# A change to a kernel

A Trainium2 kernel in raw Bass. Each change is traced through the code before it is run; then its result is given, and at the end why.

## The inputs

From the reference program:

~~~python
D_MODEL = 1024
BATCH = 1
SEQ = 256
DEPTH = 1
GRID_W = 64
CTX_LEN = 256
N_BRANCH = 3
D_BR = D_MODEL // 2
HY_ORDER = 2
HY_BANDS = 16
HY_POS_DIM = 1 + 2 * HY_BANDS
HY_FILTER_HID = 64
HY_DECAY_SLOW = 3.07
HY_DECAY_FAST = 15.35
FN_GROUPS = 4
FN_GROUP_W = D_BR // FN_GROUPS
ML_HEADS = 4
ML_HD = D_BR // ML_HEADS
ML_CHUNK = 128
ML_FGATE_LO = 3.0
ML_FGATE_HI = 6.0
P_HY = 3 * D_BR
P_FN = D_BR
P_ML = 4 * D_BR
P_MLG = 4 * ML_HEADS
P_GATE = N_BRANCH * D_MODEL
OFF_FN = P_HY
OFF_ML = OFF_FN + P_FN
OFF_MLG = OFF_ML + P_ML
OFF_GATE = OFF_MLG + P_MLG
P_TOT = OFF_GATE + P_GATE
MOE_GROUPS = 4
MOE_PER_GROUP = 4
MOE_EXPERTS = MOE_GROUPS * MOE_PER_GROUP
MOE_TOPK = 2
EXPERT_HID = D_MODEL // 4
EPS = 1e-6
DEPTH_2 = 2
HEAD_DIM = 64
D_MIX = D_MODEL
A_HEADS = (3 * D_MIX) // (8 * HEAD_DIM)
A_WIDTH = A_HEADS * HEAD_DIM
IDX_HEADS = 4
IDX_DIM = HEAD_DIM
DSA_TOPK_MAX = 256
B_HEADS = D_MIX // (4 * HEAD_DIM)
B_QK_DIM = HEAD_DIM // 2
B_WIDTH = B_HEADS * HEAD_DIM
def setup_inputs(seed=0):
    out = dict(first_inputs(seed))
    for name, value in second_inputs(seed + 1).items():
        if name != "x":
            out[name + "_2"] = value
    return out
def setup_inputs(seed=0):
    import zlib
    import numpy as np
    out = dict(_drawn_inputs(seed))
    spreads = {}
    factors = {'norm1_w': 3.059,
     'norm2_w': 5.322,
     'hy_f_freq': 3.845,
     'ml_conv_b': 8.0,
     'ml_norm_w': 5.69,
     'moe_rg_b': 8.0,
     'moe_re_b': 8.0,
     'diff_lambda_2': 3.7,
     'diff_subln_2': 8.0,
     'g_attn_2': 6.464,
     'g_ffn_2': 5.451,
     'g_final_2': 5.578}
    for name, (base, spread) in spreads.items():
        noise = np.random.default_rng([zlib.crc32(name.encode()), seed]).standard_normal(out[name].shape)
        drawn = base * np.exp(spread * noise) if base else spread * noise
        out[name] = __import__('jax').numpy.asarray(drawn.astype(out[name].dtype))
    for name, factor in factors.items():
        out[name] = (out[name] * factor).astype(out[name].dtype)
    return out
~~~

## The kernel

This version passes the check below. Parts that the changes do not touch are left out, as marked.

~~~python
import math
from contextlib import ExitStack
import concourse.bass as bass
import numpy as np
from concourse import mybir
F32 = mybir.dt.float32
I32 = mybir.dt.int32
ALU = mybir.AluOpType
ACT = mybir.ActivationFunctionType
AX = mybir.AxisListType
P = 128
T = 256
NT = T // P
D = 1024
KD = D // P
# ... lines 16 to 27 left out
A_H, B_H, C_H, HD = 6, 4, 6, 64
# ... lines 29 to 31 left out
EPS, SUB_EPS = 1e-6, 1e-5
# ... lines 33 to 66 left out
    for name, src, at, n in COLS:
# ... lines 68 to 138 left out
MERGE_ORDER = (2, 1, 0)
# ... lines 140 to 152 left out
def half_done(sem, p, half):
    name = PASSES[p]
    if half and name not in ("k", "v"):
        return sem("units_used"), USED["in1"][IN1_UNIT[name]]
    return sem("half_mm"), sum(1 + (PASSES[i] in ("k", "v")) for i in range(p)) + 1 + half
# ... lines 158 to 215 left out
for _i, (_n, _j) in enumerate(RELEASES):
# ... lines 217 to 228 left out
R_PJ, R_FM, R_SM, R_PT, R_IX, R_SEL, R_ROT = 0, 5512, 10376, 12424, 13448, 13960, 14480
R_SG, R_AT = 0, 512
R_MG, R_MA, R_MT, R_YA, R_HE, R_SE, R_ST, R_YE, R_IOTA, R_MW, R_YB, R_ROW = 0, 2048, 4096, 6144, 8192, 9728, 9920, 10944, 11968, 12096, 12288, 14400
FM_COLS = (0, 128, 256, 384, 320, 512, 640, 768, 704, 836, 964, 1092, 1220, 1604, 1732, 1860, 1988, 2116, 2244)
FM_QA, FM_KA, FM_QI, FM_KI, FM_QB, FM_KB, FM_QC, FM_KC = 0, (3, 4), 5, (7, 8), 9, 11, 13, 16
NFM = len(FM_COLS)
TURNS = {"index": (5, 9), "B": (9, 13), "A": (0, 4), "A_last": (4, 5), "C0": (13, 15), "C1": (15, 17), "C2": (17, 19)}
TURN_BANK = {"index": 4, "B": 4, "A": 6, "A_last": 7, "C0": 2, "C1": 2, "C2": 2}
def turned_count(l, name):
    return len(TURNS) * l + list(TURNS).index(name) + 1
# ... lines 239 to 244 stand in the diff
PAIRS, TILE = {4: (0, 2, 1, 3), 2: (0, 1)}, {4: 1, 2: 2}
LAM_INIT = [0.8 - 0.6 * math.exp(-0.3 * l) for l in range(2)]
def build(nc, A, blob_in, out):
    with ExitStack() as ctx:
        def sb(name, shape, dt=F32):
            return ctx.enter_context(nc.sbuf_tensor(name, shape, dt))
        sems = {}
        def sem(name):
            if name not in sems:
                sems[name] = ctx.enter_context(nc.semaphore(name))
            return sems[name]
# ... lines 256 to 260 left out
        hT = sb("hT", [P, KD, T])
# ... lines 262 to 266 left out
        subln = sb("subln", [P, 2, HD])
        lamt = sb("lamt", [P, 8])
# ... lines 269 to 279 left out
        st = sb("st", [P, 16])
# ... lines 281 to 288 left out
        dn = sb("dn", [P, 16])
        posi = sb("posi", [P, NT], I32)
        posf = sb("posf", [P, NT])
        ang = rt[:, :, :].rearrange("p b n -> p (b n)")[:, 0:96].rearrange("p (a b n) -> p a b n", a=4, b=NT)
# ... lines 293 to 301 stand in the diff
        def const(name, n=P):
            o, w = CONST[name]
            return blob[0:n, o:o + w]
        def const2(name):
            return const(name).rearrange("p (b n) -> p b n", b=NT)
        def region(off, *shape):
            n = int(np.prod(shape))
            v = arena[:, off:off + n]
            if len(shape) == 1:
                return v
            names = "abcd"[:len(shape)]
# ... lines 313 to 318 stand in the diff
                                 for n, r in (("w1", 33), ("w2", 64), ("vec", 64), ("feats", 33)))
        fa, fb, fc, fd = (region(R_FT + 256 * i, T)[0:64] for i in range(4))
        fw3 = grow[0:64, :, :].rearrange("p a n -> p (a n)")
        wmlg = grow[:, 1, 768:1024].rearrange("p (k n) -> p k n", k=KD)
# ... lines 323 to 335 left out
        xn2 = xn[:, :].rearrange("p (b n) -> p b n", b=NT)
        hTc = late[:, :].rearrange("p (k n) -> p k n", k=KD)
        all_ps = ps[:, :, :].rearrange("p b n -> p (b n)")
# ... lines 339 to 342 left out
        cells = ring[:, :, :].rearrange("p s n -> p (s n)").rearrange("p (c n) -> p c n", c=NCELL)
        DMA2 = 32
        used = sem("units_used")
# ... lines 346 to 351 stand in the diff
            return arena[:, at_:at_ + DBR]
        def sq(b, o, ri):
            at_ = R_SQ + o * 2048 + b * 1024 + ri * DBR
# ... lines 355 to 359 left out
        def _(sp):
# ... lines 361 to 365 left out
            def columns(s, src, width, of=ring, ready=full):
                dst = of[:, s, 0:KD * width].rearrange("p (k n) -> p k n", k=KD)
                for a, b in ((0, 3), (3, 6), (6, 8)):
                    sp.dma_start(dst[:, a:b, :], src[a * P:b * P, :].rearrange("(k p) n -> p k n", p=P)).then_inc(ready[s], 16)
            def chunk(s, wg, wu, wd):
                for i, w in enumerate((wg, wu)):
# ... lines 372 to 375 left out
            def straight(name, j):
# ... lines 377 to 380 left out
                elif name == "ada1":
                    columns(s, A["w_ada_2"][0, :, h], 512, quads, quad_full)
                elif name == "ada2":
                    columns(s, A["w_ada_2"][1, :, h], 512)
                elif name == "in1":
# ... lines 386 to 397 left out
            def gate_and_branch(s, j):
                k, half = MERGE_ORDER[j // 2], j % 2
                src = A["w_in"][0, :, GATE0 + (2 * k + half) * 512:GATE0 + (2 * k + half + 1) * 512]
                dst = ring[:, s, 0:4096].rearrange("p (k n) -> p k n", k=KD)
# ... lines 402 to 412 left out
            def gate_up_cell(name, step, k):
# ... lines 414 to 417 left out
                for i, (w1, w2) in enumerate(((g1, g2), (u1, u2))):
                    dst = cells[:, cell, i * width:(i + 1) * width]
# ... lines 420 to 422 left out
                    else:
                        sp.dma_start(dst, w2[job, rows, base:base + width]).then_inc(cell_full[cell], 16)
            def down_cell(name, step, m):
# ... lines 426 to 428 left out
                dst = cells[:, cell, :].rearrange("p (r n) -> p r n", r=2)
                base = 1024 * c
                for r in range(2):
# ... lines 432 to 435 left out
                    sp.dma_start(dst[:, r, :], src).then_inc(cell_full[cell], 16)
# ... lines 437 to 451 left out
            for b in range(NT):
                sp.wait_ge(sem("y_final"), b + 1)
                sp.dma_start(out[0, b * P:(b + 1) * P, :], xn2[:, b, :]).then_inc(sem("stored"), 16)
            sp.wait_ge(sem("stored"), 16 * NT)
        @block.gpsimd
        def _(pool):
# ... lines 458 to 463 left out
            pool.dma_start(rowv[:, :], A["b_in"][0, ML0 + 2 * DBR:MLG0].partition_broadcast(P)).then_inc(sem("rows_in"), 16)
            pool.dma_start(mlnw[:, :], A["ml_norm_w"][0].partition_broadcast(P)).then_inc(sem("rows_in"), 16)
            pool.dma_start(rb1[:, 0:4], A["moe_rg_b"][0].partition_broadcast(P)).then_inc(sem("rows_in"), 16)
            pool.dma_start(rb1[:, 4:20], A["moe_re_b"][0].partition_broadcast(P)).then_inc(sem("rows_in"), 16)
            pool.dma_start(rw[:, :, 0:4], A["moe_rg_w"][0].rearrange("(k p) n -> p k n", p=P)).then_inc(sem("rows_in"), 16)
            pool.dma_start(rw[:, :, 4:20], A["moe_re_w"][0].rearrange("(k p) n -> p k n", p=P)).then_inc(sem("rows_in"), 16)
            pool.dma_start(subln[:, :, :].rearrange("p a b -> p (a b)"),
                           A["diff_subln_2"].rearrange("a b -> (a b)").partition_broadcast(P)).then_inc(sem("rows_in"), 16)
            pool.dma_start(posi[:, :], A["positions_2"][0].rearrange("(b p) -> p b", p=P), allow_slow_non_contiguous=True).then_inc(sem("rows_in"), 16)
# ... lines 473 to 480 left out
            for i, name in enumerate(("moe1", "moe2")):
# ... lines 482 to 485 left out
                with pool.Else():
                    pool.wait_ge(sem(f"{name}_index"), 1)
                    pool.wait_ge(sem(f"{name}_stored"), 16 * (MOE_JOBS[name] - 1))
                    for t_ in range(picked[name]):
                        for b in range(NT):
                            dst = region((R_YA, R_YB)[t_], NT, D)[:, b, :]
# ... lines 492 to 496 left out
        def _(pe):
# ... lines 498 to 617 left out
            def piece(p, i):
# ... lines 619 to 621 left out
                src, half = source(p), i // 2
# ... lines 623 to 876 left out
            branch_of(8)
            gates_of(10)
            branch_of(9)
# ... lines 880 to 892 stand in the diff
                            last.then_inc(used, 1)
                    if b == 0:
                        last.then_inc(sem("first_rows_mm"), 1)
            def chunk_mm(s, n, first, last_, src=hT, cols=T, base=4, between=None):
# ... lines 897 to 908 left out
                for hb in range(2):
                    pe.wait_ge(sem("act_ready"), n + 1 + hb)
                    for b in range(cols // P):
                        for half in range(2):
                            o = 4096 + hb * 1024 + half * 512
                            m_ = mm(ps[:, base + 2 * b + half, :], region(R_AT, 2, T)[:, hb, b * P:(b + 1) * P],
# ... lines 915 to 918 left out
            def moe_mm(name, i):
# ... lines 920 to 925 left out
                for b in range(NT):
                    for s_ in range(b + 1):
# ... lines 928 to 972 left out
                def spread(p):
                    b, half = divmod(p, 2)
# ... lines 975 to 1052 left out
            def router(name, i):
                for r in range(2):
                    pe.wait_ge(sem("hT_high" if r else "hT_low"), 2 * TRS.index(name) + 2)
                    for g in range(4):
                        last = mm(ps[32 * g:32 * g + 32, 3, 0:T], rw[:, 4 * r + g, :], hT[:, 4 * r + g, :], start=r == 0, stop=r == 1)
# ... lines 1058 to 1064 left out
            out_proj("out1", macc)
            turn("x2")
            router("x2", 0)
            moe_mm("moe1", 0)
            for l in range(2):
# ... lines 1070 to 1076 stand in the diff
                    w, entry = IN2_COLS[j][1], PLAN[f"in2_{l}"][0][j]
                    if b == 0 and ks[0] == 0:
                        unit(entry)
                        if j >= 2:
                            pe.wait_ge(sem("pj_in"), 6 * l + j - 1)
                    for k in ks:
                        if j == 0 and b == 0:
                            hT_part(f"a{l}", k)
                        last = mm(ps[:, 2 * (j % 2) + b, 0:w], hT[:, k, b * P:(b + 1) * P], w512(entry[0], k, 0, w, w),
                                  start=k == 0, stop=k == KD - 1)
                    if b and ks[-1] == KD - 1:
                        last.then_inc(used, 1)
                whole, first, second = range(KD), range(KD // 2), range(KD // 2, KD)
                def turn_heads(name):
                    i0, i1 = TURNS[name]
                    for i in range(i0, i1):
                        for b in range(NT):
                            o = (i - i0) * T + b * P
                            last = nc.tensor.transpose(ps[:, TURN_BANK[name] + o // 512, o % 512:o % 512 + P],
                                                       pj[:, b, FM_COLS[i]:FM_COLS[i] + P], ident)
                    last.then_inc(sem("fm_mm"), 1)
                def heads_turned(name):
                    pe.wait_ge(sem("fm_in"), turned_count(l, name))
                def index_scores():
                    heads_turned("index")
                    for qb in range(NT):
                        ns = (qb + 1) * P
                        for h in range(4):
                            p0 = 64 * (h % 2)
                            last = mm(ps[:, 4 + 2 * qb + h % 2, (h // 2) * T:(h // 2) * T + ns],
                                      fm[p0:p0 + 64, FM_QI + h // 2, qb * P:(qb + 1) * P], fm[p0:p0 + 64, FM_KI[h % 2], 0:ns],
                                      start=True, stop=True)
                        last.then_inc(sem("ix_mm"), 1)
                def scores(j):
                    br, h0, n, qb = JOBS[j]
                    ns = (qb + 1) * P
                    if j:
                        pe.wait_ge(sem("masked"), jobs0 + (j if j <= 4 else j - 1))
                    for k in range(n):
                        if br == "B":
                            tile = k
                            q_, k_ = one_head[h0 // 4][:, k, :], fm[:, FM_KB + h0 // 4, :]
                        else:
                            i, tile = PAIRS[n][k], TILE[n] * k
                            h = h0 + i
                            rows = slice(64 * (h % 2), 64 * (h % 2) + 64)
                            q_ = fm[rows, (FM_QA if br == "A" else FM_QC) + h // 2, :]
                            k_ = fm[rows, FM_KA[h % 2] if br == "A" else FM_KC + h // 2, :]
                        last = mm(ps[:, SCORE_BANK[j] + tile // 2, (tile % 2) * T:(tile % 2) * T + ns],
                                  q_[:, qb * P:(qb + 1) * P], k_[:, 0:ns], start=True, stop=True)
                    last.then_inc(sem("s_mm"), 1)
                def probs_turn(j):
                    br, h0, n, qb = JOBS[j]
                    if br == "B":
                        pe.wait_ge(sem("probs"), 4 * l + j + 1)
                    else:
                        pe.wait_ge(sem("exped"), jobs0 + j + 1)
                    if j == 4:
# ... lines 1135 to 1141 stand in the diff
                def values(j):
                    br, h0, n, qb = JOBS[j]
                    pe.wait_ge(sem("pt_in"), jobs0 + j + 1)
                    if j:
                        pe.wait_ge(sem("o_in"), jobs0 + j)
                    for i in range(n // 2 if br == "B" else n):
                        v_ = {"A": O_VA, "B": O_VB + (h0 // 2 + i) * HD, "C": O_VC + (h0 + PAIRS[n][i]) * HD}[br]
                        for sbk in range(qb + 1):
                            last = mm(ps[:, OUT_BANK[j], i * HD:(i + 1) * HD], pt[:, i, sbk, :], pj[:, sbk, v_:v_ + HD],
                                      start=sbk == 0, stop=sbk == qb)
                    last.then_inc(sem("o_mm"), 1)
# ... lines 1153 to 1158 left out
                turn_heads("index")
# ... lines 1160 to 1166 left out
                turn_heads("B")
                project(3, 1, first)
                heads_turned("B")
                pe.wait_ge(sem("qb_masked"), l + 1)
                scores(0)
                project(3, 1, second)
                scores(1)
                project(4, 0, first)
                pe.wait_ge(sem("roped"), 4 * l + 3)
                turn_heads("A")
                project(4, 0, second)
                heads_turned("A")
                turn_heads("A_last")
                probs_turn(0)
                scores(2)
                project(4, 1, first)
                heads_turned("A_last")
                values(0)
                probs_turn(1)
                scores(3)
                project(4, 1, second)
                values(1)
                project(5, 0, whole)
                probs_turn(2)
                scores(4)
                project(5, 1, whole)
                values(2)
# ... lines 1194 to 1220 stand in the diff
                        ada(2, c, 2)
                        s = unit(entry)
                        chunk_mm(s, 2 * c + 2, c == 0, c == NCH - 1, between=(lambda: ada(2, NA - 1, 2)) if c == NCH - 1 else None)
            pe.wait_ge(sem("rw2_in"), 16)
# ... lines 1225 to 1227 left out
        def _(act):
            ac = nc.scalar.activation
            def sqrt_of(i, width, src, dst):
                act.wait_ge(sem("ms"), i)
                ac(dst, src, ACT.Sqrt).then_inc(sem("std"), 1)
            def row_std(src, b, at, scale=1.0):
                ac(region(R_MA, D), src[:, b, :], ACT.Square, scale=scale, accum_out=st[:, at + b:at + b + 1])
                act.drain()
                ac(st[:, at + 2 + b:at + 3 + b], st[:, at + b:at + b + 1], ACT.Sqrt, scale=1.0 / D, bias=const("eps")
                   ).then_inc(sem("row_std"), 1)
            def block_stds(c, again=False):
                ac(warm[:, :], const("ones")[:, 0:1], ACT.Sqrt)
                for b in range(NT):
                    act.wait_ge(sem("block_in"), NT * c + b + 1)
                    row_std(x, b, 0)
                    if again:
                        act.wait_ge(sem("row_scaled"), b + 1)
                        row_std(xn2, b, 8, st[:, 4 + b:5 + b])
# ... lines 1246 to 1253 left out
            def turned(n, dst, gain, shift, bank=4):
                act.wait_ge(sem("turned"), 2 * n)
                for k in range(KD // 2, KD):
                    last = ac(dst[:, k, :], ps[:, bank + k // 2, (k % 2) * T:(k % 2 + 1) * T], ACT.Identity,
                              bias=shift[:, k:k + 1], scale=gain[:, k:k + 1])
                    if k % 2:
                        last.then_inc(sem("hT_high"), 1)
            def strip_in(i):
# ... lines 1262 to 1264 left out
                ac(quads[:, s, 4096:4608], ps[:, 2, :], ACT.Copy).then_inc(sem("strip_in"), 1)
# ... lines 1266 to 1282 left out
            for b in range(NT):
                ac(region(R_EXP + 2048 * b, 2048), region(R_DEC, 2048), ACT.Exp, scale=const("tneg")[:, b:b + 1]).then_inc(sem("decay"), 1)
# ... lines 1285 to 1290 left out
            def z_in(name, half):
                p = PASSES.index(name)
                act.wait_ge(*half_done(sem, p, half))
                dst, b0 = targets[name]
# ... lines 1295 to 1297 left out
            def spectrum_in(i):
                o, ri = ((1, 0), (1, 1), (0, 0), (0, 1))[i]
                act.wait_ge(sem("spectra_mm"), i + 1)
                ac(kf[:, o, ri, :], ps[:, 6:8, :].rearrange("p b n -> p (b n)"), ACT.Copy).then_inc(sem("spectra_in"), 1)
            def ml_exp(j):
                act.wait_ge(sem("ml_w"), j + 1)
                w = xn[:, (j % 2) * 1024:(j % 2 + 1) * 1024]
                ac(w, w, ACT.Exp).then_inc(sem("ml_exp"), 1)
# ... lines 1306 to 1319 left out
            ac(srow, ps[:, 6:8, :].rearrange("p b n -> p (b n)"), ACT.Copy).then_inc(sem("filter_rows_in"), 1)
# ... lines 1321 to 1344 left out
            ac(gm, gm, ACT.Ln, bias=1.0).then_inc(sem("function_done"), 1)
            strip_in(15)
            act.wait_ge(sem("ml_cols_mm"), 1)
            ac(en[:, :].rearrange("p (b d h) -> p b d h", b=NT, d=2),
               ps[:, 4, 0:128].rearrange("p (b d x) -> p b d x", b=NT, d=2)[:, :, :, 0:NH], ACT.Exp, scale=-1.0).then_inc(sem("ml_cols"), 1)
# ... lines 1350 to 1361 left out
            def gate_sigmoid(n):
                k, half = MERGE_ORDER[n // 4], (n // 2) % 2
# ... lines 1364 to 1366 left out
                for i in range(2):
                    last = ac(sgm[:, n % 2, i, :], ps[:, 2 * (n % 2), i * T:(i + 1) * T], ACT.Sigmoid,
                              bias=col("bg", k * 8 + half * 4 + 2 * (n % 2) + i))
                last.then_inc(sem("mg_sig"), 1)
            def hyena_rows(o):
                act.wait_ge(sem("hy_t"), o + 1)
                ac(vt, ps[:, 4:6, :], ACT.Copy).then_inc(sem("hy_rows"), 1)
            act.wait_ge(sem("fnet_mm"), 1)
            ac(xn[:, :], all_ps[:, 2048:4096], ACT.Copy).then_inc(sem("fnet_in"), 1)
            gate_sigmoid(0)
            act.wait_ge(sem("fnet_mm"), 2)
            ac(z[:, ZFN:ZFN + 4, :], ps[:, 4:6, :].rearrange("p b (a n) -> p (b a) n", a=2), ACT.Copy).then_inc(sem("fnet_in"), 1)
            gate_sigmoid(1)
            act.wait_ge(sem("ml_t"), 1)
            ac(z[:, ZQ:ZQ + 4, :], ps[:, 6:8, :].rearrange("p b (a n) -> p (b a) n", a=2), ACT.Copy).then_inc(sem("ml_yT"), 1)
# ... lines 1382 to 1388 left out
            ac(lamt[:, 0:4], lamt[:, 0:4], ACT.Exp).then_inc(sem("function_done"), 1)
# ... lines 1390 to 1397 left out
            def moe_silu(name, i):
# ... lines 1399 to 1404 left out
                def he_in(j, x0):
                    act.wait_ge(sem(f"{name}_gathered"), j + 1)
                    for k in range(KD // 2, KD):
                        last = ac(he[:, j % 2, k, :], ps[:, x0 + k // 4, (k % 4) * CAP:(k % 4 + 1) * CAP], ACT.Identity,
                                  bias=mod[:, 24 + k:25 + k], scale=ga[:, 8 + k:9 + k])
# ... lines 1410 to 1441 left out
                def large_rows(rounds, s):
                    act.wait_ge(used, rounds * units + dn[s][-1][3])
                    for t_ in range(8):
                        for q in range(4):
                            last = ac(xn2[32 * (t_ % 4):32 * (t_ % 4) + 32, t_ // 4, q * 256:(q + 1) * 256],
                                      ps[32 * q:32 * q + 32, t_ // 2, (t_ % 2) * 256:(t_ % 2 + 1) * 256], ACT.Copy)
# ... lines 1448 to 1465 left out
            def router_in(i):
                act.wait_ge(sem("router_mm"), 2 * i + 1)
                ac(scores_of, ps[:, 3, 0:T], ACT.Copy).then_inc(sem("router_rows"), 1)
            act.wait_ge(sem("consts_in"), 16)
            block_stds(0)
            turned(3, hT, ga[:, 8:16], mod[:, 24:32])
            router_in(0)
            act.wait_ge(sem("rt_max"), 1)
            for b in range(NT):
                ac(rt[:, b, 24:28], rt[:, b, 0:4], ACT.Exp, bias=rt[:, b, 28:29], accum_out=rt[:, b, 29:30])
            ac(rt[:, :, 31:32], rt[:, :, 30:31], ACT.Exp).then_inc(sem("rt_exp"), 1)
            moe_silu("moe1", 0)
# ... lines 1478 to 1485 stand in the diff
                    c, w = IN2_COLS[j]
                    act.wait_ge(used, USED[f"in2_{l}"][j])
                    bank = 2 * (j % 2)
                    ac(region(R_PJ, NT, D_IN)[:, :, c:c + w], ps[:, bank:bank + 2, 0:w], ACT.Copy).then_inc(sem("pj_in"), 1)
                def heads_in(name):
                    i0, i1 = TURNS[name]
                    act.wait_ge(sem("fm_mm"), turned_count(l, name))
                    at = TURN_BANK[name] * 512
                    ac(region(R_FM, NFM * T)[:, i0 * T:i1 * T], all_ps[:, at:at + (i1 - i0) * T], ACT.Copy).then_inc(sem("fm_in"), 1)
                def exps(j):
                    _, _, n, qb = JOBS[j]
# ... lines 1497 to 1504 stand in the diff
                    heads = n // 2 if br == "B" else n
                    act.wait_ge(sem("pt_mm"), jobs0 + j + 1)
                    dst, src_ = pt[:, 0:heads * 2 * P], all_ps[:, 3072:3072 + heads * 2 * P]
                    if qb == 0:
                        dst, src_ = (t.rearrange("p (h s n) -> p h s n", s=2, n=P)[:, :, 0, :] for t in (dst, src_))
                    ac(dst, src_, ACT.Copy).then_inc(sem("pt_in"), 1)
                project_in(0)
                heads_in("index")
                project_in(1)
                for qb in range(NT):
# ... lines 1515 to 1517 left out
                    ns = (qb + 1) * P
                    src = ps[:, 4 + 2 * qb:6 + 2 * qb, :].rearrange("p b (a n) -> p (b a) n", a=2)
                    ac(region(R_SM, 4, T)[:, :, 0:ns], src[:, :, 0:ns], ACT.Relu).then_inc(sem("ix_in"), 1)
                project_in(2)
                heads_in("B")
                exps(0)
                project_in(3)
                heads_in("A")
                exps(1)
                heads_in("A_last")
                probs_in(0)
                exps(2)
                probs_in(1)
                project_in(4)
                exps(3)
# ... lines 1533 to 1549 stand in the diff
                    for c in range(NCH):
                        chunk_silu(2 * c + 2)
                    block_stds(3)
            router_in(1)
            act.wait_ge(sem("rt_max"), 2)
            ac(rt[:, :, 31:32], rt[:, :, 30:31], ACT.Exp).then_inc(sem("rt_exp"), 1)
# ... lines 1556 to 1558 left out
        def _(dve):
            v = nc.vector
            fence = dve.drain
            def bc(ap, *shape):
                return ap.to_broadcast(list(shape))
            def reduce_angle(r, a, k):
                v.tensor_scalar(k, a, 1.0 / (2 * math.pi), ROUND, ALU.mult, ALU.add)
                fence()
                v.tensor_scalar(k, k, ROUND, None, ALU.subtract)
# ... lines 1568 to 1588 left out
            def mod_in(a, u0, u1, bank):
                dve.wait_ge(used, USED[f"ada{a}"][u1 - 1])
                v.tensor_copy(modn[:, 4 * u0:4 * u1], ps[:, bank, 4 * u0:4 * u1]).then_inc(sem("mod_in"), 1)
            v.memset(cstrip[:, :, :], 0.0).then_inc(sem("cstrip_zero"), 1)
            v.memset(dn[:, :], 0.0).then_inc(sem("act_ready"), 2)
            def rstd(i, src):
# ... lines 1595 to 1597 left out
                v.tensor_scalar(st[:, 0:2], st[:, 0:2], 1.0 / D, EPS, ALU.mult, ALU.add).then_inc(sem("ms"), 1)
# ... lines 1599 to 1601 left out
            def norm_rows(i, src):
                rstd(i, src)
                for b in range(NT):
                    v.tensor_scalar(xn2[:, b, :], src[:, b, :], st[:, 4 + b:5 + b], None, ALU.mult).then_inc(sem("normed"), 1)
# ... lines 1606 to 1613 left out
            def block_rows(count, b):
# ... lines 1615 to 1617 left out
                v.tensor_scalar(xn2[:, b, :], x[:, b, :], st[:, 4 + b:5 + b], None, ALU.mult).then_inc(sem("normed"), 1)
# ... lines 1619 to 1629 left out
            v.tensor_scalar(st[:, 0:2], st[:, 0:2], 1.0 / D, EPS, ALU.mult, ALU.add).then_inc(sem("ms"), 1)
# ... lines 1631 to 1634 left out
            for b in range(NT):
                v.tensor_scalar(xn2[:, b, :], x[:, b, :], st[:, 4 + b:5 + b], None, ALU.mult).then_inc(sem("normed"), 1)
            for i, (b, o) in enumerate((b, o) for b in range(NT) for o in range(2)):
                bank = (0, 4, 6, 0)[i]
# ... lines 1639 to 1690 left out
            def o_in(b):
# ... lines 1692 to 1732 left out
            dve.wait_ge(sem("rows_in"), 16 * N_ROWS_IN)
# ... lines 1734 to 1806 left out
            for j in range(8):
# ... lines 1808 to 1813 left out
                v.tensor_tensor(w, w, all_ps[:, 3072:4096], ALU.mult).then_inc(sem("ml_p"), 1)
# ... lines 1815 to 1834 left out
            v.tensor_scalar(st[:, 0:8], st[:, 0:8], 1.0 / P, EPS, ALU.mult, ALU.add).then_inc(sem("ms"), 1)
# ... lines 1836 to 1846 left out
            def merge(n):
                half = (n // 2) % 2
# ... lines 1849 to 1861 left out
            def hyena_products(o):
# ... lines 1863 to 1873 left out
                v.tensor_tensor(yy[:, 1, :], yy[:, 1, :], flat_vt, ALU.subtract).then_inc(sem("hy_y"), 1)
# ... lines 1875 to 1907 left out
            v.tensor_copy(grow[:, :, :].rearrange("p a n -> p (a n)"), all_ps[:, 2048:4096]).then_inc(sem("gaterow_in"), 1)
# ... lines 1909 to 1933 left out
            def gate_rows(a):
# ... lines 1935 to 1939 left out
                v.tensor_copy(grow[:, :, :].rearrange("p a n -> p (a n)"), all_ps[:, 2048:4096]).then_inc(sem("gaterow_in"), 1)
# ... lines 1941 to 1945 left out
            def out_add(stage, i, count):
                dve.wait_ge(sem("first_rows_mm"), i)
                add_gated(0, 0, D, all_ps[:, 0:D], 0).then_inc(sem("block_in"), 1)
                block_rows(count, 0)
                for half in range(2):
                    dve.wait_ge(used, USED[stage][half])
# ... lines 1952 to 1987 left out
            def router1():
# ... lines 1989 to 2005 left out
                v.tensor_tensor(both(30, 1), both(33, 1), both(32, 1), ALU.subtract).then_inc(sem("rt_max"), 1)
# ... lines 2007 to 2015 left out
            def router2():
# ... lines 2017 to 2021 left out
                v.tensor_tensor(both(30, 1), both(33, 1), both(32, 1), ALU.subtract).then_inc(sem("rt_max"), 1)
# ... lines 2023 to 2032 left out
            def moe_act(name, i, between):
# ... lines 2034 to 2044 left out
                yb = region(R_YB, NT, D)
# ... lines 2046 to 2141 left out
                def rows_in():
                    dve.wait_ge(sem(f"{name}_rows"), 16 * NT * picked[name])
                    for b in range(NT):
                        v.tensor_scalar(ya[:, b, :], ya[:, b, :], roww[:, b:b + 1], None, ALU.mult)
                    fence()
                    for b in range(NT):
                        v.scalar_tensor_tensor(ya[:, b, :], yb[:, b, :], roww[:, 2 + b:3 + b], ya[:, b, :], ALU.mult, ALU.add)
                    fence()
                    for b in range(NT):
                        add_gated(b, 0, D, ya[:, b, :], 1)
                    fence()
# ... lines 2153 to 2198 left out
            def first_scaled(b):
# ... lines 2200 to 2202 left out
                v.reciprocal(st[:, 4 + b:5 + b], st[:, 2 + b:3 + b]).then_inc(sem("row_scaled"), 1)
# ... lines 2204 to 2209 left out
            def last_rows(b):
# ... lines 2211 to 2213 left out
                v.tensor_scalar(xn2[:, b, :], xn2[:, b, :], st[:, 4 + b:5 + b], None, ALU.mult).then_inc(sem("y_final"), 1)
# ... lines 2215 to 2221 left out
            for b in range(NT):
# ... lines 2223 to 2227 left out
                v.tensor_scalar(xn2[:, b, :], x[:, b, :], st[:, 12 + b:13 + b], None, ALU.mult).then_inc(sem("normed"), 1)
            for l in range(2):
# ... lines 2230 to 2232 left out
                jobs0 = len(JOBS) * l
                def rotate(units, off, heads, w, half, f):
# ... lines 2235 to 2237 left out
                    c_, s_ = (bc(t[:, :, f:f + half].unsqueeze(2), P, NT, heads, half) for t in (cosn, sinn))
# ... lines 2239 to 2251 left out
                rel = region(R_SM, 4, T)
                buf = (region(R_SM + 4 * T, 2, T), region(R_IX, 2, T))
                sc = [[buf[qb][:, i, 0:(qb + 1) * P] for i in range(2)] for qb in range(NT)]
                tops = (top[:, :], rt[:, 0, 0:8])
                for qb in range(NT):
                    ns = (qb + 1) * P
                    dve.wait_ge(sem("ix_in"), NT * l + qb + 1)
                    v.tensor_scalar(sc[qb][0], rel[:, 0, 0:ns], wix[:, qb, 0:1], None, ALU.mult)
                    for h in range(1, 4):
                        fence()
                        last = v.scalar_tensor_tensor(sc[qb][0], rel[:, PAIRS[4][h], 0:ns], wix[:, qb, h:h + 1], sc[qb][0],
# ... lines 2263 to 2265 left out
                    v.tensor_tensor(sc[qb][0], sc[qb][0], causal[:, qb, 0:ns], ALU.add)
# ... lines 2267 to 2277 left out
                for qb in range(NT):
                    ns = (qb + 1) * P
                    v.tensor_tensor(sel[:, qb, 0:ns], sc[qb][1], causal[:, qb, 0:ns], ALU.add)
                fence()
                rotate(2, O_QB, 16, 32, 4, 8)
                dve.wait_ge(sem("fm_in"), turned_count(l, "B"))
                fm = region(R_FM, NFM, T)
                for i in range(2 * B_H):
# ... lines 2286 to 2328 stand in the diff
                    src = ps[:, OUT_BANK[j], 0:heads * HD].rearrange("p (h n) -> p h n", n=HD)
# ... lines 2330 to 2372 stand in the diff
                norm_columns(5 + 2 * l, hT, ga[:, 8:16], mod[:, 24:32])
                if l == 0:
                    for c in range(NCH):
                        chunk_act(2 * c + 2)
# ... lines 2377 to 2384 left out
                    add_gated(0, 0, D, all_ps[:, 2048:2048 + D], 1).then_inc(sem("block_in"), 1)
                    dve.wait_ge(used, USED["ff"][NCH - 1])
                    add_gated(1, 0, D, all_ps[:, 2048 + D:4096], 1).then_inc(sem("block_in"), 1)
# ... lines 2388 to 2417 left out
~~~

## The check

Each version is built for the chip and then run in the instruction-level simulator with its race detector on. The run must end, and the outputs must be finite and agree with the reference within bounds. A version can fail by a data race, a semaphore race, a deadlock, NaN or inf, wrong values, a read of memory that it has not written, or a refusal by the build. The simulator fills memory that was never written with NaN and refuses most reads of bytes that still belong to an earlier tile. The race detector takes semaphore waits and drains, with what follows from them, as order. Queue order serves between TensorE's matmuls and transposes, except in the row-tile case below; on another engine it does not order a compute instruction's write after an earlier compute instruction's read, whatever the distance. It also counts as data races, when nothing orders them, two engines on one PSUM bank and 32-partition quadrant, reads included; two matmuls from different row tiles of one tiling mode into one bank and quadrant; and two Pool instructions in which different Q7 cores both read or both write the same 16 partitions, the cores being counted from each operand's start partition. A wait on an engine's compute instruction covers its earlier compute instructions. Most reads of SBUF or PSUM bytes last written under another tensor's name are refused, padding included.

## Change 1, to the kernel above

~~~diff
--- before.py
+++ after.py
@@ -239,6 +239,9 @@
 JOBS = [(br, h0, n, qb) for br, h0, n in (("B", 0, 4), ("B", 4, 4), ("A", 0, 4), ("A", 4, 2), ("C", 0, 4), ("C", 4, 2))
         for qb in range(NT)]
 SCORE_BANK = [4 if j < 4 or j % 2 == 0 else 0 for j in range(len(JOBS))]
+SM_CELL = [0, 1, 2, 0, 1, 2, 3, 0, 1, 2, 3, 0]
+SM_AT = [R_SM, R_SM + 4 * T, R_FM + 5 * T, R_FM + 9 * T]
+SM_BEFORE = [max([i for i in range(j) if SM_CELL[i] == SM_CELL[j]], default=None) for j in range(len(JOBS))]
 OUT_BANK = [7 if j < 4 else 3 for j in range(len(JOBS))]
 RMS = ("x1", "ctx", "x2", "final1", "a0", "f0", "a1", "f1", "final2")
 TRS = ("x1", "ctx", "x2", "a0", "f0", "a1", "f1")
@@ -293,9 +296,6 @@
         lamj = rt[:, 1, 0:32]
         cosn = sb("cosn", [P, NT, 12])
         sinn = sb("sinn", [P, NT, 12])
-        amx = sb("amx", [P, 2, 4])
-        asum = sb("asum", [P, 2, 4])
-        ars = sb("ars", [P, 2, 8])
         top = sb("top", [P, 8])
         wix = sb("wix", [P, NT, 4])
         ps = ctx.enter_context(nc.psum_tensor("ps", [P, 8, 512], F32))
@@ -313,6 +313,7 @@
             return v.rearrange(f"p ({' '.join(names)}) -> p {' '.join(names)}", **dict(zip(names, shape)))
         def col(name, k, n=1):
             return colv[:, COL[name] + k:COL[name] + k + n]
+        amx, asum, ars = (region(R_ROT + 768 + 16 * i, 4, 4) for i in range(3))
         ident = const("ident")
         h_flat = hT[:, :, :].rearrange("p k n -> p (k n)")
         fw1, fw2, fcol, feats = (h_flat[0:r, FILTER[n][0]:FILTER[n][0] + FILTER[n][1]]
@@ -346,6 +347,8 @@
         DMA3 = 48
         N_ROWS_IN = 8
         scores_of = region(R_ST, T)
+        def sm_of(j):
+            return region(SM_AT[SM_CELL[j]], 4, T)
         one_head = [rowv[:, :].rearrange("p (h n) -> p h n", h=4), late[:, 0:D].rearrange("p (h n) -> p h n", h=4)]
         def pq(b, o, ri):
             at_ = R_PQ[b, o] + ri * DBR
@@ -880,13 +883,15 @@
             gates_of(11)
             branch_of(10)
             branch_of(11)
-            def out_proj(name, src):
+            def out_proj(name, src, ready=None):
                 slots_ = [0, 0]
                 for b in range(NT):
                     for half, entry in enumerate(PLAN[name][0]):
                         if b == 0:
                             slots_[half] = unit(entry)
                         for k in range(KD):
+                            if ready and b == 0 and half == 0:
+                                ready(k)
                             last = mm(ps[:, 2 * b + half, :], src[:, k, b * P:(b + 1) * P], w512(slots_[half], k),
                                       start=k == 0, stop=k == KD - 1)
                         if b:
@@ -1070,7 +1075,6 @@
                 turn(f"a{l}", 4 - 4 * l)
                 pj = region(R_PJ, NT, D_IN)
                 fm = region(R_FM, NFM, T)
-                sm = region(R_SM, 2, 4, T)
                 pt = region(R_PT, 4, NT, P)
                 jobs0 = len(JOBS) * l
                 def project(j, b, ks):
@@ -1135,7 +1139,7 @@
                         pe.wait_ge(sem("o_in"), jobs0 + j)
                     for i in range(n // 2 if br == "B" else n):
                         for sbk in range(qb + 1):
-                            src = sm[:, j % 2, 2 * i if br == "B" else i, sbk * P:(sbk + 1) * P]
+                            src = sm_of(j)[:, 2 * i if br == "B" else i, sbk * P:(sbk + 1) * P]
                             o = (i * 2 + sbk) * P
                             last = nc.tensor.transpose(ps[:, 6 + o // 512, o % 512:o % 512 + P], src, ident)
                     last.then_inc(sem("pt_mm"), 1)
@@ -1194,27 +1198,44 @@
                 probs_turn(3)
                 pe.wait_ge(sem("pj_in"), 6 * (l + 1))
                 scores(5)
-                values(3)
                 pe.wait_ge(sem("roped"), 4 * l + 4)
                 turn_heads("C0")
+                values(3)
+                scores(6)
+                heads_turned("C0")
+                turn_heads("C1")
+                def turn_rows(ks, bank):
+                    for i, k in enumerate(ks):
+                        for b in range(NT):
+                            last = nc.tensor.transpose(ps[:, bank, i * T + b * P:i * T + (b + 1) * P], xn2[:, b, k * P:(k + 1) * P], ident)
+                    last.then_inc(sem("y_t"), 1)
                 for j in range(4, len(JOBS)):
                     probs_turn(j)
-                    if j + 2 < len(JOBS):
-                        if j == 6:
-                            heads_turned("C2")
-                        scores(j + 2)
+                    if j + 3 < len(JOBS) and j != 5:
+                        scores(j + 3)
                     values(j)
-                    if j < 6:
-                        heads_turned(f"C{j - 4}")
-                        turn_heads(f"C{j - 3}")
+                    if j == 4:
+                        heads_turned("C1")
+                        turn_heads("C2")
+                    elif j == 5:
+                        heads_turned("C2")
+                        scores(8)
+                    elif j == 9:
+                        turn_rows((0, 1), 2)
+                    elif j == 10:
+                        pe.wait_ge(sem("yT"), 4 * l + 1)
+                        turn_rows((2,), 2)
                 pe.wait_ge(sem("y_rows"), l + 1)
-                for k in range(KD):
-                    for b in range(NT):
-                        last = nc.tensor.transpose(ps[:, 4 + k // 2, (k % 2) * T + b * P:(k % 2) * T + (b + 1) * P],
-                                                   xn2[:, b, k * P:(k + 1) * P], ident)
-                last.then_inc(sem("y_t"), 1)
-                pe.wait_ge(sem("yT"), l + 1)
-                out_proj(f"out2_{l}", hT)
+                turn_rows((3, 4), 4)
+                pe.wait_ge(sem("o_in"), jobs0 + len(JOBS))
+                turn_rows((5, 6), 5)
+                turn_rows((7,), 1)
+                def rows_turned(k):
+                    if k in (0, 2, 3, 7):
+                        pe.wait_ge(sem("yT"), 4 * l + {0: 1, 2: 2, 3: 3, 7: 4}[k])
+                    elif k == 5:
+                        pe.wait_ge(sem("yT_late"), l + 1)
+                out_proj(f"out2_{l}", hT, rows_turned)
                 turn(f"f{l}")
                 if l == 0:
                     for c, entry in enumerate(PLAN["ff"][0]):
@@ -1478,8 +1499,6 @@
             block_stds(1, again=True)
             for l in range(2):
                 turned(4 + 2 * l, hT, ga, mod, 4 - 4 * l)
-                fm = region(R_FM, NFM, T)
-                sm = region(R_SM, 2, 4, T)
                 pt = region(R_PT, 4 * NT * P)
                 jobs0 = len(JOBS) * l
                 def project_in(j):
@@ -1497,8 +1516,8 @@
                     ns = (qb + 1) * P
                     act.wait_ge(sem("row_max"), jobs0 + j + 1)
                     for i in range(n):
-                        last = ac(sm[:, j % 2, i, 0:ns], sm[:, j % 2, i, 0:ns], ACT.Exp, bias=amx[:, j % 2, i:i + 1],
-                                  accum_out=asum[:, j % 2, i:i + 1])
+                        last = ac(sm_of(j)[:, i, 0:ns], sm_of(j)[:, i, 0:ns], ACT.Exp, bias=amx[:, j % 4, i:i + 1],
+                                  accum_out=asum[:, j % 4, i:i + 1])
                     last.then_inc(sem("exped"), 1)
                 def probs_in(j):
                     br, h0, n, qb = JOBS[j]
@@ -1533,17 +1552,27 @@
                 probs_in(2)
                 project_in(5)
                 exps(4)
+                heads_in("C0")
                 probs_in(3)
-                heads_in("C0")
-                for j in range(4, len(JOBS)):
-                    if j + 1 < len(JOBS):
-                        exps(j + 1)
+                exps(5)
+                heads_in("C1")
+                probs_in(4)
+                exps(6)
+                heads_in("C2")
+                probs_in(5)
+                def rows_in(n, ks, bank):
+                    act.wait_ge(sem("y_t"), 5 * l + n)
+                    ac(hT[:, ks[0]:ks[-1] + 1, :], ps[:, bank, 0:len(ks) * T].rearrange("p (a n) -> p a n", n=T), ACT.Copy
+                       ).then_inc(sem("yT"), 1)
+                for j in range(6, len(JOBS) - 1):
+                    exps(j + 1)
                     probs_in(j)
-                    if j < 6:
-                        heads_in(f"C{j - 3}")
+                    if j == 9:
+                        rows_in(1, (0, 1), 2)
+                rows_in(2, (2,), 2)
                 sqrt_of(4 + l, 8, st[:, 0:8], st[:, 8:16])
-                act.wait_ge(sem("y_t"), l + 1)
-                ac(hT[:, :, :], ps[:, 4:8, :].rearrange("p b (a n) -> p (b a) n", a=2), ACT.Copy).then_inc(sem("yT"), 1)
+                rows_in(3, (3, 4), 4)
+                rows_in(5, (7,), 1)
                 block_stds(2 + 2 * l)
                 turned(5 + 2 * l, hT, ga[:, 8:16], mod[:, 24:32])
                 if l == 0:
@@ -2286,43 +2315,45 @@
                     last = v.tensor_scalar(one_head[i // 4][:, i % 4, :], fm[:, FM_QB + i // 4, :], const("quarter")[:, i % 4:i % 4 + 1],
                                            None, ALU.mult)
                 last.then_inc(sem("qb_masked"), 1)
-                sm = region(R_SM, 2, 4, T)
                 def mask_scores(j):
                     br, h0, n, qb = JOBS[j]
                     ns = (qb + 1) * P
                     dve.wait_ge(sem("s_mm"), len(JOBS) * l + j + 1)
-                    if j >= 2:
-                        dve.wait_ge(sem("pt_mm"), len(JOBS) * l + j - 1)
+                    if SM_BEFORE[j] is not None:
+                        dve.wait_ge(sem("pt_mm"), len(JOBS) * l + SM_BEFORE[j] + 1)
+                    sm = sm_of(j)
                     scale = float(32 if br == "B" else HD) ** -0.5
                     mask = (sel if br == "A" else causal)[:, qb, 0:ns]
                     bank = SCORE_BANK[j]
                     s_ = ps[:, bank:bank + 2, :].rearrange("p b (a n) -> p (b a) n", a=2)
                     s_ = s_[:, 0:n, 0:ns] if br == "B" or n == 4 else s_[:, 0:4:2, 0:ns]
-                    v.scalar_tensor_tensor(sm[:, j % 2, 0:n, 0:ns], s_, scale, bc(mask.unsqueeze(1), P, n, ns), ALU.mult, ALU.add
+                    v.scalar_tensor_tensor(sm[:, 0:n, 0:ns], s_, scale, bc(mask.unsqueeze(1), P, n, ns), ALU.mult, ALU.add
                                            ).then_inc(sem("masked"), 1)
                     fence()
-                    v.tensor_reduce(amx[:, j % 2, 0:n], sm[:, j % 2, 0:n, 0:ns], AX.X, ALU.max)
-                    fence()
-                    v.tensor_scalar(amx[:, j % 2, 0:n], amx[:, j % 2, 0:n], -1.0, None, ALU.mult).then_inc(sem("row_max"), 1)
+                    v.tensor_reduce(amx[:, j % 4, 0:n], sm[:, 0:n, 0:ns], AX.X, ALU.max)
+                    fence()
+                    v.tensor_scalar(amx[:, j % 4, 0:n], amx[:, j % 4, 0:n], -1.0, None, ALU.mult).then_inc(sem("row_max"), 1)
                 def probs(j):
                     br, h0, n, qb = JOBS[j]
-                    ns = (qb + 1) * P
+                    ns, sm = (qb + 1) * P, sm_of(j)
                     fence()
                     dve.wait_ge(sem("exped"), len(JOBS) * l + j + 1)
-                    last = v.reciprocal(ars[:, j % 2, 0:n], asum[:, j % 2, 0:n])
-                    if br == "B":
-                        fence()
-                        for i in range(0, n, 2):
-                            v.tensor_scalar(sm[:, j % 2, i + 1, 0:ns], sm[:, j % 2, i + 1, 0:ns], ars[:, j % 2, i + 1:i + 2],
-                                            lamt[:, 4 + l:5 + l], ALU.mult, ALU.mult)
-                        fence()
-                        for i in range(0, n, 2):
-                            last = v.scalar_tensor_tensor(sm[:, j % 2, i, 0:ns], sm[:, j % 2, i, 0:ns], ars[:, j % 2, i:i + 1],
-                                                          sm[:, j % 2, i + 1, 0:ns], ALU.mult, ALU.subtract)
-                        last.then_inc(sem("probs"), 1)
+                    v.reciprocal(ars[:, j % 4, 0:n], asum[:, j % 4, 0:n])
+                    fence()
+                    for i in range(0, n, 2):
+                        v.tensor_scalar(sm[:, i + 1, 0:ns], sm[:, i + 1, 0:ns], ars[:, j % 4, i + 1:i + 2],
+                                        lamt[:, 4 + l:5 + l], ALU.mult, ALU.mult)
+                    fence()
+                    for i in range(0, n, 2):
+                        last = v.scalar_tensor_tensor(sm[:, i, 0:ns], sm[:, i, 0:ns], ars[:, j % 4, i:i + 1],
+                                                      sm[:, i + 1, 0:ns], ALU.mult, ALU.subtract)
+                    last.then_inc(sem("probs"), 1)
                 def outputs_in(j):
                     br, h0, n, qb = JOBS[j]
                     dve.wait_ge(sem("o_mm"), len(JOBS) * l + j + 1)
+                    if br != "B":
+                        v.reciprocal(ars[:, j % 4, 0:n], asum[:, j % 4, 0:n])
+                        fence()
                     heads = n // 2 if br == "B" else n
                     c = {"A": h0 * HD, "B": A_H * HD + h0 // 2 * HD, "C": (A_H + B_H + h0) * HD}[br]
                     dst = xn2[:, qb, c:c + heads * HD].rearrange("p (h n) -> p h n", n=HD)
@@ -2330,43 +2361,57 @@
                     if br == "B":
                         last = v.tensor_copy(dst, src)
                     elif n == 2:
-                        last = v.tensor_tensor(dst, src, bc(ars[:, j % 2, 0:n].unsqueeze(2), P, n, HD), ALU.mult)
+                        last = v.tensor_tensor(dst, src, bc(ars[:, j % 4, 0:n].unsqueeze(2), P, n, HD), ALU.mult)
                     else:
                         last = v.tensor_tensor(dst.rearrange("p (a b) n -> p b a n", a=2), src.rearrange("p (b a) n -> p b a n", b=2),
-                                               bc(ars[:, j % 2, 0:4].rearrange("p (b a) -> p b a", b=2).unsqueeze(3), P, 2, 2, HD),
+                                               bc(ars[:, j % 4, 0:4].rearrange("p (b a) -> p b a", b=2).unsqueeze(3), P, 2, 2, HD),
                                                ALU.mult)
                     last.then_inc(sem("o_in"), 1)
                 mask_scores(0)
                 rotate(4, O_QA, A_H + 1, HD, 8, 0)
-                for j in range(len(JOBS)):
-                    if j + 1 < len(JOBS):
-                        mask_scores(j + 1)
+                yb = xn2[:, :, A_H * HD:(A_H + B_H) * HD]
+                def squares_of_differential():
+                    fence()
+                    sq2 = region(R_ROT, NT, B_H * HD)
+                    v.tensor_tensor(sq2, yb, yb, ALU.mult)
+                    fence()
+                    v.tensor_reduce(st[:, 0:8], region(R_ROT, 8, HD), AX.X, ALU.add)
+                    fence()
+                    v.tensor_scalar(st[:, 0:8], st[:, 0:8], 1.0 / HD, SUB_EPS, ALU.mult, ALU.add).then_inc(sem("ms"), 1)
+                    for b in range(NT):
+                        yb_ = yb[:, b, :].rearrange("p (h n) -> p h n", n=HD)
+                        v.scalar_tensor_tensor(yb_, yb_, 1.0 - LAM_INIT[l], bc(subln[:, l, :].unsqueeze(1), P, B_H, HD),
+                                               ALU.mult, ALU.mult)
+                    fence()
+                for j in range(4):
+                    mask_scores(j + 1)
                     if j == 2:
                         rotate(5, O_QC, 2 * C_H, HD, 8, 0)
                     probs(j)
                     if j:
                         outputs_in(j - 1)
-                outputs_in(len(JOBS) - 1)
-                fence()
-                yb = xn2[:, :, A_H * HD:(A_H + B_H) * HD]
-                sq2 = region(R_SM, NT, B_H * HD)
-                v.tensor_tensor(sq2, yb, yb, ALU.mult)
-                fence()
-                v.tensor_reduce(st[:, 0:8], region(R_SM, 8, HD), AX.X, ALU.add)
-                fence()
-                v.tensor_scalar(st[:, 0:8], st[:, 0:8], 1.0 / HD, SUB_EPS, ALU.mult, ALU.add).then_inc(sem("ms"), 1)
+                mask_scores(5)
+                for j in range(4, len(JOBS) - 1):
+                    if j + 2 < len(JOBS):
+                        mask_scores(j + 2)
+                    outputs_in(j - 1)
+                    if j == 5:
+                        squares_of_differential()
+                last_job = len(JOBS) - 1
+                heads, pt = JOBS[last_job][2], region(R_PT, 4 * NT * P)
+                dve.wait_ge(sem("pt_mm"), jobs0 + len(JOBS))
+                v.tensor_copy(pt[:, 0:heads * 2 * P], all_ps[:, 3072:3072 + heads * 2 * P]).then_inc(sem("pt_in"), 1)
+                outputs_in(last_job - 1)
                 dve.wait_ge(sem("std"), 4 + l)
                 v.reciprocal(st[:, 8:16], st[:, 8:16])
                 fence()
                 for b in range(NT):
                     yb_ = yb[:, b, :].rearrange("p (h n) -> p h n", n=HD)
-                    v.tensor_tensor(yb_, yb_, bc(st[:, 8 + 4 * b:12 + 4 * b].unsqueeze(2), P, B_H, HD), ALU.mult)
-                fence()
-                for b in range(NT):
-                    yb_ = yb[:, b, :].rearrange("p (h n) -> p h n", n=HD)
-                    last = v.scalar_tensor_tensor(yb_, yb_, 1.0 - LAM_INIT[l], bc(subln[:, l, :].unsqueeze(1), P, B_H, HD),
-                                                  ALU.mult, ALU.mult)
+                    last = v.tensor_tensor(yb_, yb_, bc(st[:, 8 + 4 * b:12 + 4 * b].unsqueeze(2), P, B_H, HD), ALU.mult)
                 last.then_inc(sem("y_rows"), 1)
+                outputs_in(last_job)
+                dve.wait_ge(sem("y_t"), 5 * l + 4)
+                v.tensor_copy(hT[:, 5:7, :], ps[:, 5, :].rearrange("p (a n) -> p a n", n=T)).then_inc(sem("yT_late"), 1)
                 if l == 0:
                     ada_sum(2, 0)
                 out_add(f"out2_{l}", 2 + 2 * l, 7 + 4 * l)
~~~

### Trace

1. Hunks in order.
 - Tables: `SM_CELL`, `SM_AT`, `SM_BEFORE`. Score tiles now sit in four cells, two of them inside R_FM.
 - Tensors `amx`, `asum`, `ars` are removed and become arena views at R_ROT+768, four slots of 4.
 - `sm_of(j)` is added. `out_proj` gains a `ready` callback.
 - PE: `probs_turn` source; turns C0/C1/C2 and scores moved; `turn_rows` in banks 2, 2, 4, 5, 1; `y_t` five times a layer; waits on `yT` and `yT_late`.
 - ACT: `exps` on the new cells; heads_in/exps/probs_in reordered; four `rows_in`; the last `probs_in` dropped.
 - DVE: mask waits from `SM_BEFORE`; `probs` for B only; reciprocal moved to `outputs_in`; squares at j=5; the copy for job 11 into `pt`; `y_rows` before the last output; `hT[:, 5:7, :]` copied.

2. Cell geometry. A cell is 4*256 = 1024 columns. Cells 0 and 1 cover 10376 to 12424, ending at R_PT. Cell 2 starts at 5512+1280 and covers FM columns 5..8 (index). Cell 3 covers 9..12 (B). A uses 0..4 and C uses 13..18, so no live A or C column is touched.

3. Is cell 2 free at job 2? `mask_scores(2)` waits for `s_mm` 3, and PE issued `index_scores` before `scores(0)`. Closed. Cell 3 is first used by job 6: KB is last read by `scores(3)`, covered by `s_mm` 7. QB is last read by DVE for `one_head`, with many `fence()` calls in between. In layer 1, `heads_in("index")` waits on `fm_mm`, issued by PE long after the layer 0 `pt_mm` transposes.

4. Cell reuse. `SM_BEFORE` gives None, None, None, 0, 1, 2, None, 3, 4, 5, 6, 7. Job 7 waits for `pt_mm` 4, so PE has finished reading job 3. ACT's exp of the old job precedes that, because `probs_turn` waits on `exped`, or on `probs`, which DVE raises after `exped`.

5. Slots j % 4 of `amx`. Does DVE overwrite slot m while ACT reads job m-4? m=4 waits pt_mm for job 1, beyond job 0; m=5 waits job 2. m=6 has no pt wait, but DVE itself waited for `exped` 3 in `probs(2)`. m=7 follows `probs(3)`. m=8..11 wait on jobs 4..7 exactly. Closed.

6. Slots of `asum`. Job 4 is now read in `outputs_in(4)`, at DVE iteration 5. ACT's `exps(8)` waits `row_max` 9, raised by `mask_scores(8)` at iteration 6. Job 7 is read at iteration 8, and `mask_scores(11)` is at 9. The read itself is ordered after ACT: `exped` to PE `probs_turn(j)`, then `values(j)`, then `o_mm`. `ars` is DVE only and fences separate its reuse.

7. Does R_ROT+768 collide with rotate's scratch? Its body is left out. The largest call is 2*12*8 = 192 per temporary, and four of those are 768, which just fits. The arena width is also left out. `sq2` uses 512 columns of the same scratch, DVE only, behind a `fence()`. Nothing printed contradicts the placement.

8. Deadlock trace, entry. PE: `scores(5)` needs `masked` 4 (DVE j=2), then `roped` 4l+4 from rotate(5), also j=2. C0 is turned and `values(3)` needs `pt_in` 4. ACT reaches `probs_in(3)` after `exps(4)` (`row_max` 5, DVE j=3) and `heads_in("C0")`, which PE issued before `values(3)`. Closed. `scores(6)` needs `masked` 5, from DVE j=3.

9. Loop j=4. `probs_turn(4)` needs `exped` 5 and `o_in` 4. DVE: `mask_scores(5)` (`s_mm` 6, `pt_mm` 3), `mask_scores(6)` (`s_mm` 7), `outputs_in(3)`. All are already issued. `scores(7)` needs `masked` 6. `values(4)` needs `pt_in` 5: ACT passes `exps(5)`, `heads_in("C1")`, `probs_in(4)`. Then C2 is turned, and ACT's `exps(6)` does not depend on C2. At j=5 PE's `values(5)` needs `o_in` 5 from DVE iteration 5, whose `mask_scores(7)` needs only `s_mm` 8 and `pt_mm` 4. `scores(8)` follows `heads_turned("C2")`, so every C score has its columns.

10. Middle and end. j=7: `scores(10)` needs `masked` 9; `values(7)` needs `o_in` 7, DVE iteration 7. j=9: `values(9)`, then `turn_rows((0, 1), 2)`, `y_t` 1; ACT reads it after `probs_in(9)`. j=10: `probs_turn(10)` needs `exped` 11, and ACT's `exps(10)` precedes `rows_in(1)`. PE then waits `yT` 4l+1 and rewrites bank 2. j=11 needs `exped` 12, raised by ACT's `exps(11)`, whose `row_max` 12 comes from `mask_scores(11)` at DVE iteration 9.

11. Can `pt_in` be met by the wrong increment, now that two engines raise it? DVE raises it after `pt_mm` 12. PE issues `probs_turn(11)` only after `values(10)`, which waited for `pt_in` 11. So ACT's eleventh precedes DVE's twelfth, and the same wait protects `pt` and bank 6. Job 11 has two heads and qb=1, so 512 full columns are copied.

12. Output columns. k=0,1 are A heads 0..3 (jobs 4, 5; `o_in` 9 was waited). k=2 is A heads 4, 5 (jobs 6, 7). k=3,4 are columns 384..639, exactly B, behind `y_rows`. k=5,6 are C jobs 8, 9 and k=7 jobs 10, 11, behind `o_in` 12. Right values and order.

13. Banks. Bank 2 is drained by `heads_turned("C2")`. Banks 4 and 5 held job 10 and bank 1 job 11; both masks precede `y_rows` on DVE. ACT reads 4 while PE writes 5; DVE reads 5 while ACT reads 1. `out_proj` writes bank 1 only after half 0 waits at k=7 for `yT` 4l+4. Bank 2 needs `yT` 2, bank 3 `o_in` 12. `scores(j)` keeps one row tile per bank: in the A and C jobs, even heads in the first, odd in the second.

14. hT. `project(5, 1, whole)` precedes every `y_t` on PE, so the early `rows_in` writes do not race it. `rows_turned` waits at k = 0, 2, 3, 5, 7, covering 1, 4 and 6. Counts are 5 `y_t` and 4 `yT` a layer; l=1 waits 5..8, matching.

15. The differential norm: squares are taken at j=5, after `outputs_in(3)`. The reduction is fenced before subln scales `yb` in place. The rstd from the unscaled squares is applied later, an equivalent product. ACT's `sqrt_of` follows `rows_in(2)`, whose `y_t` does not wait on `std`, so no cycle forms. `probs` is raised four times a layer, as 4*l+j+1 expects.

16. Weighing. No fault appears in the printed lines. The riskiest access is the shared `pt_in` with DVE's write of `pt` and read of bank 6, closed by `dve.wait_ge(sem("pt_mm"), jobs0 + len(JOBS))` after `values(10)`. The remaining doubt is the unseen scratch and arena extent of step 7. The forecast is that the version passes.

Verdict before the run: it passes the check (chance of passing: 86 in 100).

### Result

The version passed the check. It also gave the right result on a Trainium2 chip.

## Why change 1 passed

A near version failed with a data race:

~~~text
PsumBankConflict: PSUM bank conflict (core 0): Activation READ(ps) and the earlier PE WRITE(ps) both use PSUM bank 0, partitions 0-31, and nothing orders them: the earlier instruction is PE instruction #2856 and engine Activation is only synchronized with PE instructions through #2851.
Prior Instruction I-7827 :  PE Matmult out=[dt.float32@ps_set:[[4096, 128], [1, 512]]] in=[dt.float32@ring_set+14336:[[18432, 128], [1, 512]], dt.float32@hT_set+1024:[[2048, 128], [1, 128]]] start_tensor_calc=False stop_tensor_calc=False tile_size=(128, 128) tile_position=(0, 0) 
[cut]
~~~

From that version to this one:

~~~diff
--- before.py
+++ after.py
@@ -1230,5 +1230,5 @@
                 pe.wait_ge(sem("o_in"), jobs0 + len(JOBS))
                 turn_rows((5, 6), 5)
-                turn_rows((7,), 0)
+                turn_rows((7,), 1)
                 def rows_turned(k):
                     if k in (0, 2, 3, 7):
@@ -1573,5 +1573,5 @@
                 sqrt_of(4 + l, 8, st[:, 0:8], st[:, 8:16])
                 rows_in(3, (3, 4), 4)
-                rows_in(5, (7,), 0)
+                rows_in(5, (7,), 1)
                 block_stds(2 + 2 * l)
                 turned(5 + 2 * l, hT, ga[:, 8:16], mod[:, 24:32])
~~~

The easiest place to break was the last row turn. `turn_rows((7,), 1)` puts two transposes into bank 1, and ACT empties them with `rows_in(5, (7,), 1)`. PE goes straight on into `out_proj`, whose first group (`b == 0`, `half == 0`) writes bank 0 from k = 0. `rows_turned` waits for `yT` 4l+4, ACT's copy of these rows, only at k = 7. Seven matmuls, k = 0 to 6, are therefore issued into bank 0 before that wait. Bank 1 is first written by half 1, after k = 7 of half 0, so the wait covers it.

The near version used bank 0 in both calls. Its message pairs an ACT read of `ps` with a PE matmul into bank 0. The matmul has `start_tensor_calc=False stop_tensor_calc=False`, so it is neither k = 0 nor k = 7: one of the matmuls ahead of the wait. The ACT read is likely `rows_in(5, (7,), 0)`; the message does not print that instruction in full.

The deciding rule is the check's: two engines on one bank and 32-partition quadrant, with nothing ordering them, is a data race. The Trainium skill's PSUM page gives the same rule and calls it a hardware error, `PSUM_COLLISION`. This version passed the check and gave the right result on a chip; no chip run of the near version is shown.

The trace in hindsight. The forecast was right. Step 13 decided it: "`out_proj` writes bank 1 only after half 0 waits at k=7 for `yT` 4l+4", the very order the near version lacked. Step 16 ranked the shared `pt_in` as riskiest; that closure holds, but the run points at bank 1. Recounted: `SM_BEFORE`, five `y_t` and four `yT` a layer, four `probs` a layer, and the 1024-column cells all agree. 

Step 7 rested on left-out lines: rotate's scratch size was a guess, and the arena extent is not printed. The pass shows that `amx`, `asum` and `ars` at R_ROT+768 fit and do no harm there, without confirming the guessed 768 columns.

To carry over. When a PSUM bank is reused for rows that another engine drains just before an accumulation loop, find the first matmul into that bank and check that the wait for the drain stands before it, not later in the same k loop.
